# A change to a kernel

A Trainium2 kernel in raw Bass. Each change is traced through the code before it is run; then its result is given, and at the end why.

## The inputs

From the reference program:

~~~python
D_MODEL = 1024
BATCH = 1
SEQ = 512
DEPTH = 1
GRID_W = 64
CTX_LEN = 256
HEAD_DIM = 64
ATTN_HEADS = 8
ATTN_KV_HEADS = 2
GQA_GROUP = ATTN_HEADS // ATTN_KV_HEADS
RET_HEADS = 8
ATTN_WIDTH = ATTN_HEADS * HEAD_DIM
KV_WIDTH = ATTN_KV_HEADS * HEAD_DIM
RET_WIDTH = RET_HEADS * HEAD_DIM
MIX_WIDTH = ATTN_WIDTH + RET_WIDTH
IN_PROJ_WIDTH = ATTN_WIDTH + 2 * KV_WIDTH + 4 * RET_WIDTH
SPLITS = (ATTN_WIDTH, ATTN_WIDTH + KV_WIDTH, ATTN_WIDTH + 2 * KV_WIDTH,
          ATTN_WIDTH + 2 * KV_WIDTH + RET_WIDTH, ATTN_WIDTH + 2 * KV_WIDTH + 2 * RET_WIDTH,
          ATTN_WIDTH + 2 * KV_WIDTH + 3 * RET_WIDTH)
FFN_HIDDEN = -(-8 * D_MODEL // (3 * 256)) * 256
N_MOD = 6
QBLOCK = 128
RET_CHUNK = 128
ROPE_BASE = 10000.0
ATTN_SCALE = HEAD_DIM ** -0.5
EPS = 1e-6
N_MIXERS = 2
N_HY_LAYERS = (DEPTH + N_MIXERS - 1) // N_MIXERS
N_ML_LAYERS = DEPTH // N_MIXERS
SHORT_W = 3
HY_EMB_BANDS = 16
HY_EMB_DIM = 1 + 2 * HY_EMB_BANDS
HY_FILTER_WIDTH = 64
ML_HEADS = 4
def setup_inputs(seed=0):
    out = dict(first_inputs(seed))
    for name, value in second_inputs(seed + 1).items():
        if name != "x":
            out[name + "_2"] = value
    return out
def setup_inputs(seed=0):
    import zlib
    import numpy as np
    out = dict(_drawn_inputs(seed))
    spreads = {}
    factors = {'g_post_mix': 3.685,
     'g_pre_ffn': 2.929,
     'g_post_ffn': 3.753,
     'q_norm_g': 8.0,
     'k_norm_g': 8.0,
     'mod_b_2': 3.708,
     'norm_g_2': 8.0,
     'final_g_2': 19.845,
     'hy_b_in_2': 8.0,
     'hy_sc_b_2': 8.0,
     'hy_f_b1_2': 8.0,
     'hy_f_b2_2': 8.0,
     'hy_f_b3_2': 7.363,
     'hy_freq_2': 8.0,
     'hy_b_out_2': 200.0,
     'ffn_conv_b_2': 58.98}
    for name, (base, spread) in spreads.items():
        noise = np.random.default_rng([zlib.crc32(name.encode()), seed]).standard_normal(out[name].shape)
        drawn = base * np.exp(spread * noise) if base else spread * noise
        out[name] = jnp.asarray(drawn.astype(out[name].dtype))
    for name, factor in factors.items():
        out[name] = (out[name] * factor).astype(out[name].dtype)
    return out
~~~

## The kernel

This version passes the check below. Parts that the changes do not touch are left out, as marked.

~~~python
from contextlib import ExitStack
import numpy as np
import concourse.bass as bass
from concourse import mybir
F32 = mybir.dt.float32
F32R = mybir.dt.float32r
ALU = mybir.AluOpType
ACT = mybir.ActivationFunctionType
P = 128
D = 1024
KT = D // P
L = 512
LC = 256
LA = L + LC
# ... lines 15 to 44 left out
DERS = [("mod", 2 * MODU), ("mod2", MODU), ("a_mix", KT), ("a_ctx", KT), ("p_mix", KT), ("a_ffn", KT),
        ("p_ffn", KT), ("a_hy", KT), ("p_hy", KT), ("a_ffn2", KT), ("silu_c", 3 * KT), ("lg_f", 8), ("lg_b", 8),
# ... lines 47 to 55 left out
PHASES = [("mod_a", 16, U1, False), ("w_in", 22, U1, True), ("mod_b", 2 * MODU - 16, U1, False),
# ... lines 57 to 67 left out
class Own:
    def __init__(self, eng, sem):
        self.eng, self.sem, self.n, self.i, self.per = eng, sem, 0, None, 0
    def __call__(self, ins):
        ins.then_inc(self.sem, 1)
        self.n += 1
        self.eng.wait_ge(self.sem, self.n if self.i is None else self.base + self.i * self.per + (self.n - self.base))
# ... lines 75 to 82 left out
def build(nc, xT, ctxT, cols, mats, w, rope, dist, posT, fw, fwout, decay, fwd, inv, out):
    def sb(name, at, shape, dt=F32):
        return nc.alloc_sbuf_tensor_at(name, shape, dt, offset=BASE + at)
    with ExitStack() as stack:
# ... lines 87 to 100 left out
        X = sb("X", o_x, [P, KT, L])
# ... lines 102 to 108 left out
        Y = sb("Y", o_h, [P, KT, L])
# ... lines 110 to 113 left out
        rstdc = sb("rstdc", o_t + 16 * K, [P, LC])
        accc = sb("accc", o_t + 17 * K, [P, LC])
# ... lines 116 to 123 left out
        Hc = sb("Hc", o_r, [P, 2, KT, LC], F32R)
        Xc = sb("Xc", o_r + 16 * K, [P, KT, LC])
# ... lines 126 to 153 left out
        Ym = sb("Ym", o_r, [P, KT, L])
# ... lines 155 to 223 left out
        n_t = [sem("n_tD"), sem("n_tP")]
# ... lines 225 to 238 left out
                                              sem("h_cv"))
        h_tp = sem("h_tp")
        h_ct = sem("h_ct")
        h_cp = sem("h_cp")
        k_h, k_ab, k_hp, k_col, k_f, k_e, k_k = (sem("k_h"), sem("k_ab"), sem("k_hp"), sem("k_col"), sem("k_f"),
                                                 sem("k_e"), sem("k_k"))
        y_b, y_c, y_z, z_tr, z_n, z_f, z_e, z_b, z_q, z_y = (
            sem("y_b"), sem("y_c"), sem("y_z"), sem("z_tr"), sem("z_n"), sem("z_f"), sem("z_e"), sem("z_b"),
            sem("z_q"), sem("z_y"))
        i_mm, i_ev, i_val, i_hi, i_h = sem("i_mm"), sem("i_ev"), sem("i_val"), sem("i_hi"), sem("i_h")
        o_ev = sem("o_ev")
        z_p, z_w = sem("z_p"), sem("z_w")
        k_abs, k_sum, k_inv = sem("k_abs"), sem("k_sum"), sem("k_inv")
        m_lg, g_rs, g_val, g_gate = sem("m_lg"), sem("g_rs"), sem("g_val"), sem("g_gate")
        a_hi = sem("a_hi")
        block = stack.enter_context(nc.Block())
        NCTX = 10
        NV = 5
        NROPE = 13
        DVE_TAPS, POOL_TAPS = (0, 1, 2, 3, 5), (6, 7, 8)
        PE_SUMS = (3, 5)
        def totals(k):
            return len([j for j in range(k + 1) if j not in PE_SUMS])
        NH = {0: 0, 1: KT, 3: 2 * KT, 5: 3 * KT, 6: 4 * KT}
        NX = {2: 0, 4: KT}
        def last_tile(eng, k):
# ... lines 265 to 270 stand in the diff
            if t >= 4:
                k, kt = (t - 4) // KT, (t - 4) % KT
                eng.wait_ge(n_x if k in NX else n_h, (NX[k] if k in NX else NH[k]) + kt + 1)
        LAG = 2
        STEPS = 32 + LAG
        GN_BANK = (1, 2, 3, 6)
        def ret_steps(s):
            s -= LAG
            return range(s * 3 // 2, (s + 1) * 3 // 2) if s >= 0 else range(0)
        def mod_units(s):
            if not 0 <= s < 32:
                return range(0)
            first = 16 + 2 * s + 2 * ((s + 3) // 4)
            return range(first, first + (4 if s % 4 == 0 else 2))
        OFF_PE = (1, 4, 6, 9, 11, 14)
        ON_PE = [m for m in range(16) if m not in OFF_PE]
        MOD_A = len(ON_PE) + 2 * len(OFF_PE)
        @block.sync
        def _(sp):
            def load(name, i, dst_slot, src):
                sp.dma_start(wraw[:, dst_slot, 0:WIDTH[name]], src).then_inc(wload[dst_slot], 16)
            def load_static(name, i):
                g = START[name] + i
                if g >= RAW:
                    split, ordinal = KIND[g - RAW]
                    if split:
# ... lines 297 to 319 left out
            for i in range(RAW, 16):
                if i < RAW + 2:
                    k0 = (i - RAW) * (KT // 2)
                    sp.dma_start(X[:, k0:k0 + KT // 2, :], xT[:, k0:k0 + KT // 2]).then_inc(s_x, 16)
                if i == 8:
                    sp.dma_start(Xc[:, :, :], ctxT).then_inc(s_xc, 16)
                load_static("mod_a", i)
            for i in range(22):
                load_static("w_in", i)
# ... lines 329 to 360 left out
            for q in range(2):
                sp.wait_ge(n_fin[0], 3 * (q + 1))
                sp.wait_ge(n_fin[1], q + 1)
                sp.dma_start(out[:, 4 * q:4 * q + 4], Y[:, 4 * q:4 * q + 4, :]).then_inc(s_out, 16)
# ... lines 365 to 372 left out
        def split_lo(dve, name, i, r=None):
            o, g, n = ORD[name] + i, START[name] + i, WIDTH[name]
            k = 0 if r is None else r
            dve.wait_ge(w_hi, k * RAW + (o + 1))
            nc.vector.tensor_tensor(wsp[:, o % 2, 1, 0:n], wraw[:, g % RAW, 0:n],
                                    wsp[:, o % 2, 0, 0:n].bitcast(F32), ALU.subtract).then_inc(w_lo, 1)
        def split_matmuls(pe, o, psum, h, kts, wk0, first, last, ready=None):
            mm = None
            for kt in kts:
# ... lines 382 to 384 left out
                for a, b in ((0, 0), (0, 1), (1, 0)):
                    mm = nc.tensor.matmul(psum, wsp[:, o % 2, a, wk * P:(wk + 1) * P], h[:, b, kt, :],
                                          start=first and kt == kts[0] and (a, b) == (0, 0),
                                          stop=last and kt == kts[-1] and (a, b) == (1, 0))
            return mm
        def mod_a_multiply(eng, ops, e, i, which):
            m = OFF_PE[i]
            eng.wait_ge(wload[m % RAW], 16 * (m // RAW + 1))
# ... lines 393 to 397 left out
        def mod_multiply(eng, ops, m):
            g, e = START["mod_b"] + m - 16, (m - 16) % 2
            eng.wait_ge(wload[g % RAW], 16 * (g // RAW + 1))
# ... lines 401 to 406 left out
        def _(pe):
# ... lines 408 to 425 left out
            def total(k):
                pe.wait_ge(n_acc, KT * (k + 1))
                n = LC if k == 1 else L
# ... lines 429 to 438 left out
            def squares_total(k, kts=range(KT)):
                pe.wait_ge(n_rt, k)
                for kt in kts:
                    q = k * KT + kt
                    pe.wait_ge(n_sq, q + 1)
                    nc.tensor.matmul(PS[:, 6, :], ones[:, :], sqb[:, q % 2, :], start=kt == 0,
                                     stop=kt == KT - 1).then_inc(n_acc, 1)
# ... lines 446 to 463 left out
            def aux(n):
# ... lines 465 to 478 left out
                elif n < NV + NROPE:
# ... lines 480 to 484 left out
                    if n == NV or 10 <= n < 14:
                        mm = nc.tensor.matmul(PS[:, 5, :], bones[:, :], SQ[:, 0:L], start=True, stop=True)
                        if n == NV:
                            mm = nc.tensor.matmul(PS[:, 6, 0:LC], bones[:, :], SQ[:, L:LA], start=True, stop=True)
                        mm.then_inc(q_ss, 1)
            for n in range(22):
                pe.wait_ge(w_lo, ORD["w_in"] + n + 1)
                if n >= 2:
                    pe.wait_ge(q_ev, n - 1)
                mm = split_matmuls(pe, ORD["w_in"] + n, PS[:, n % 2, :], H, range(KT), 0, True, True,
                                   (n_h, 0) if n == 0 else None)
                if n < NCTX:
                    mm = split_matmuls(pe, ORD["w_in"] + n, PS[:, 2 + n % 2, 0:LC], Hc, range(KT), 0, True, True,
# ... lines 498 to 596 left out
            squares_total(3)
# ... lines 598 to 613 left out
                        if not first and u % 2 == 0:
                            pe.wait_ge(free, i * 2 + (base + u // 2 - 1))
                        k0 = u % 2 * FH
                        split_matmuls(pe, ORD[name] + u, PS[:, u // 2, :], hid, range(k0, k0 + FH), k0, u % 2 == 0,
                                      u % 2 == 1, (h_lo, base_h) if first and u < 2 else None).then_inc(w_done, 1)
                four(0, True)
                with pe.Fori(1, 4) as i:
                    four(i, False)
            pairs("ffn_in", 2 * KT, h_sl, 0, h_val, 0)
            down("ffn_out", 0, n_y, KT)
            total(4)
            pe.wait_ge(s_hyc, 32)
            def spectrum_part(a, cos_src, sin_src, c, f, b0):
                src = cos_src if a % 2 == 0 else sin_src
                for mt in range(2):
                    mm = nc.tensor.matmul(PS[:, b0 + a, :], fwdt[:, a, mt, f * P:(f + 1) * P],
                                          src[:, (a // 2) * 2 + mt, c * 512:(c + 1) * 512], start=mt == 0,
                                          stop=mt == 1)
                if cos_src is not sin_src and a == 1 and f == 0:
                    for mt in range(2):
                        mm = nc.tensor.matmul(PS[0:1, b0 + a, :], fwdt[:, a, mt, 0:1],
                                              cos_src[:, mt, c * 512:(c + 1) * 512], start=mt == 0, stop=mt == 1)
                return mm
            def spectrum(cos_src, sin_src, c, f, b0):
                for a in range(4):
                    mm = spectrum_part(a, cos_src, sin_src, c, f, b0)
# ... lines 640 to 646 stand in the diff
            squares_total(5, range(5, KT))
            filter_tile(4)
            pe.wait_ge(k_hp, 4)
            for a in range(4):
                mm = spectrum_part(a, HP, HM, 0, 0, 0)
                if a < 3:
                    filter_tile(5 + a)
            mm.then_inc(k_f, 1)
            for k in range(1, 4):
                if k == 1:
                    pe.wait_ge(n_rt, 6)
                    pe.wait_ge(k_ab, 8)
                else:
                    pe.wait_ge(k_hp, 8)
                    pe.wait_ge(k_k, k - 1)
                spectrum(HP, HM, k // 2, k % 2, 4 * (k % 2)).then_inc(k_f, 1)
            pe.wait_ge(k_sum, 8)
            pe.wait_ge(k_k, 3)
            for j in range(KT):
                mm = nc.tensor.matmul(PS[:, 0, j:j + 1], absum[:, j * P:(j + 1) * P], ones[:, 0:1],
                                      start=True, stop=True)
            mm.then_inc(k_col, 1)
            def hy_four(i, first):
                for u in range(4):
                    pe.wait_ge(w_lo, i * 4 + (ORD["hy_in"] + u + 1))
                    if first and u == 0:
# ... lines 673 to 708 left out
                pe.wait_ge(w_lo, ORD["hy_out"] + n + 1)
                if n >= 2:
                    pe.wait_ge(o_ev, n - 1)
                split_matmuls(pe, ORD["hy_out"] + n, PS[:, n % 2, :], H, range(KT), 0, True, True,
                              (i_h, 0) if n == 0 else None).then_inc(w_done, 1)
            total(6)
            pairs("up", 4 * KT, h_ct, 0, h_val, FT)
            down("down", FT, n_x, 3 * KT)
            total(7)
        @block.scalar
        def _(act):
            own = Own(act, s_act)
            SC = nc.scalar
            def root(k):
                if k in PE_SUMS:
                    act.wait_ge(n_acc, KT * (k + 1))
                else:
                    act.wait_ge(n_ss, totals(k))
                if k >= 2:
                    last_tile(act, k - 1)
                SC.activation(rtmp[:, :], PS[:, 6, :], ACT.Ln, bias=col("eps")).then_inc(n_rt, 1)
                act.wait_ge(n_rt, k + 1)
                SC.activation(rstd[:, :], rtmp[:, :], ACT.Exp, scale=-0.5).then_inc(n_rs, 1)
            def square(q, src, n=L):
                if q >= 2:
# ... lines 734 to 740 stand in the diff
                return dert[:, a:a + 1]
            def mod2_col(chunk, kt):
                return der("mod2", KT * chunk + kt)
            act.wait_ge(s_small, 80)
            SC.activation(der("silu_c", 0, 3 * KT), col("c", 0, 3 * KT), ACT.Silu).then_inc(silu_c, 1)
            SC.activation(der("lg_f", 0, 8), col("dec_f", 0, 8), ACT.Exp).then_inc(m_lg, 1)
            SC.activation(der("lg_b", 0, 8), col("dec_b", 0, 8), ACT.Exp).then_inc(m_lg, 1)
            for l in range(3):
                act.wait_ge(f_arg, l + 1)
                if l:
                    act.wait_ge(f_mm, l + 1)
                SC.activation((fh if l < 2 else feat)[:, :], fa[:, :], ACT.Sin).then_inc(f_sin, 1)
            act.wait_ge(s_x, 32)
            for kt in range(KT):
                square(kt, X[:, kt, :])
            act.wait_ge(s_xc, 16)
            for kt in range(KT):
                square(KT + kt, Xc[:, kt, :], LC)
            act.wait_ge(n_ss, 1)
            SC.activation(rtmp[:, :], PS[:, 6, :], ACT.Ln, bias=col("eps")).then_inc(n_rt, 1)
            act.wait_ge(n_ss, 2)
            SC.activation(accc[:, :], PS[:, 5, 0:LC], ACT.Ln, bias=col("eps")).then_inc(n_rt, 1)
            act.wait_ge(n_rt, 1)
            act.wait_ge(n_rt, 2)
            SC.activation(rstd[:, :], rtmp[:, :], ACT.Exp, scale=-0.5).then_inc(n_rs, 1)
            SC.activation(rstdc[:, :], accc[:, :], ACT.Exp, scale=-0.5).then_inc(n_rs, 1)
            split_hi(act, "w_in", 0)
            split_hi(act, "w_in", 1)
            for kt in range(KT):
                high(0, kt, H[:, 0, kt, :], mod_col(0, kt))
            for kt in range(KT):
                high(1, kt, Hc[:, 0, kt, :], mod_col(0, kt, 1), LC)
            def normed_head(n):
                return n == NV or 10 <= n < 14
            for n in range(22):
                act.wait_ge(w_done, ORD["w_in"] + n + 1)
                if n + 2 < 22:
                    split_hi(act, "w_in", n + 2)
                lat, ctx = PS[:, n % 2, :], PS[:, 2 + n % 2, 0:LC]
# ... lines 780 to 782 left out
                if normed_head(m):
                    act.wait_ge(q_ss, 1 if m == NV else m - 8)
                    if m == NV:
                        own(SC.activation(RT[:, L:LA], PS[:, 6, 0:LC], ACT.Sqrt, bias=col("eps")))
# ... lines 787 to 876 left out
            for n in range(8):
# ... lines 878 to 881 left out
                SC.activation(Ym[:, n, :], PS[:, n % 2, :], ACT.Copy).then_inc(n_y, 1)
            root(2)
            for kt in range(KT):
                act.wait_ge(n_x, kt + 1)
                square(3 * KT + kt, X[:, kt, :])
# ... lines 887 to 906 left out
                ffn_four(i, False, False)
            ffn_four(FT // 2 - 1, False, True)
            split_hi(act, "ffn_out", 0)
            split_hi(act, "ffn_out", 1)
            def down_four(i, last):
                for u in range(4):
                    act.wait_ge(w_done, i * 4 + (ORD["ffn_out"] + u + 1))
                    if not (last and u >= 2):
                        split_hi(act, "ffn_out", u + 2, i)
                    j = u // 2
                    if u % 2:
                        act.wait_ge(n_acc, i * 2 + (4 * KT + j - 1))
                        SC.activation(sqb[:, j, :], PS[:, j, :], ACT.Square).then_inc(n_sq, 1)
                        SC.activation(Y[:, i * 2 + j, :], PS[:, j, :], ACT.Copy).then_inc(n_y, 1)
            act.wait_ge(h_lo, FT)
            with act.Fori(0, 3) as i:
                down_four(i, False)
            down_four(3, True)
            root(4)
            def squares(kts):
                for kt in kts:
                    act.wait_ge(n_x, KT + kt + 1)
                    square(5 * KT + kt, X[:, kt, :])
            def absolute(j):
                act.wait_ge(k_hp, j + 1)
                if j >= 2:
# ... lines 933 to 939 stand in the diff
            squares(range(5, KT))
            root(5)
            absolute(2)
            absolute(3)
            split_hi(act, "hy_in", 0)
            split_hi(act, "hy_in", 1)
            for j in range(4, 8):
                absolute(j)
                for kt in (2 * j - 8, 2 * j - 7):
                    high(5, kt, H[:, 0, kt, :], mod2_col(0, kt))
            act.wait_ge(k_ab, 8)
            for k in range(4):
                act.wait_ge(k_f, k + 1)
                if k >= 2:
                    act.wait_ge(k_k, k - 1)
                own(SC.activation(kE[:, k % 2, 0, :], PS[:, 4 * (k % 2), :], ACT.Copy))
                SC.activation(kE[:, k % 2, 1, :], PS[:, 4 * (k % 2) + 1, :], ACT.Copy).then_inc(k_e, 1)
            act.wait_ge(y_c, 1)
            def hy_four(i, first, last):
                for u in range(4):
                    act.wait_ge(w_done, i * 4 + (ORD["hy_in"] + u + 1))
                    if not (last and u >= 2):
                        split_hi(act, "hy_in", u + 2, i)
                    if not first or u >= 2:
                        act.wait_ge(y_c, i * 4 + u)
                    SC.activation(cb_[:, u % 2, 1:L + 1], PS[:, u % 2, :], ACT.Identity,
# ... lines 966 to 998 left out
            for n in range(8):
# ... lines 1000 to 1006 left out
                if n:
                    act.wait_ge(n_x, 2 * KT + n)
                    square(6 * KT + n - 1, X[:, n - 1, :])
            act.wait_ge(n_x, 3 * KT)
            square(7 * KT - 1, X[:, KT - 1, :])
# ... lines 1012 to 1050 left out
            def last_four(i, last):
                for u in range(4):
                    act.wait_ge(w_done, i * 4 + (ORD["down"] + u + 1))
                    if not (last and u >= 2):
                        split_hi(act, "down", u + 2, i)
                    j = u // 2
                    if u % 2:
                        act.wait_ge(n_x, i * 2 + (3 * KT + j + 1))
                        act.wait_ge(n_acc, i * 2 + (7 * KT + j - 1))
                        SC.activation(sqb[:, j, :], X[:, i * 2 + j, :], ACT.Square).then_inc(n_sq, 1)
            with act.Fori(0, 3) as i:
                last_four(i, False)
            last_four(3, True)
            root(7)
        @block.gpsimd
        def _(pool):
            own = Own(pool, s_pool)
            PL = nc.gpsimd
            def sums(k, n=L, kts=range(KT)):
                for kt in kts:
                    q = k * KT + kt
                    pool.wait_ge(n_sq, q + 1)
                    if kt == 0:
                        if k >= 2:
                            pool.wait_ge(n_ss, totals(k - 1))
                        PL.tensor_copy(acc_of(k), sqb[:, q % 2, 0:n]).then_inc(n_acc, 1)
                    else:
                        pool.wait_ge(n_acc, q)
# ... lines 1079 to 1085 stand in the diff
                    PL.tensor_scalar(tb[:, t % 4, 0:n], tb[:, t % 4, 0:n], der(gain, kt), None,
                                     ALU.mult).then_inc(n_t[1], 1)
            def mod_a_product(i):
                if i:
                    pool.wait_ge(a_sum[1], i)
                mod_a_multiply(pool, PL, 1, i, 1)
                pool.wait_ge(a_pr[1], i + 1)
                pm = aprod[:, 1, :]
                own(PL.tensor_tensor(pm[:, 0:512], pm[:, 0:512], pm[:, 512:1024], ALU.add))
                own(PL.tensor_tensor(pm[:, 0:256], pm[:, 0:256], pm[:, 256:512], ALU.add))
                PL.tensor_tensor(asum[:, 2 * i + 1, :], pm[:, 0:128], pm[:, 128:256], ALU.add).then_inc(a_sum[1], 1)
            pool.wait_ge(silu_c, 1)
            for i in range(3):
                mod_a_product(i)
            sums(0)
            sums(1, LC)
            pool.wait_ge(m_gain, 1)
            scaled(0, X, "a_mix")
            scaled(1, Xc, "a_ctx", LC)
            def abs_sum(j):
                c, t, ab = j // 4, j % 4, aab[:, j % 2, :, :]
                cs = slice(c * 512, (c + 1) * 512)
                pool.wait_ge(k_abs, j + 1)
                if t == 0:
                    PL.tensor_tensor(absum[:, cs], ab[:, 0, :], ab[:, 1, :], ALU.add).then_inc(k_sum, 1)
                else:
# ... lines 1112 to 1128 left out
            pool.wait_ge(w_done, ORD["w_in"] + 22)
# ... lines 1130 to 1136 left out
            scaled(2, Ym, "p_mix")
            scaled(3, X, "a_ffn")
            sums(4)
            scaled(4, Y, "p_ffn")
            for j in range(4):
                abs_sum(j)
            scaled(5, X, "a_hy", L, range(0, 4))
            abs_sum(4)
            scaled(5, X, "a_hy", L, range(4, KT))
# ... lines 1146 to 1166 left out
            scaled(6, X, "a_ffn2")
# ... lines 1168 to 1174 left out
                        src = gb[:, j, dy:dy + ROWS, dx:dx + GRID_W]
                        wcol = der("taps", 9 * j + tap)
                        own(PL.tensor_tensor((cvt if n else cvb)[:, :, :], src,
                                             wcol.unsqueeze(2).to_broadcast([P, ROWS, GRID_W]), ALU.mult))
                        if n:
                            ins = PL.tensor_tensor(cvb[:, :, :], cvb[:, :, :], cvt[:, :, :], ALU.add)
                        if 0 < n < len(POOL_TAPS) - 1:
                            own(ins)
                    ins.then_inc(h_cp, 1)
            with pool.Fori(0, FT // 2) as i:
                own.enter(i, 4 * (len(POOL_TAPS) - 1))
                up_two(i)
            own.leave(FT // 2)
            sums(7)
            pool.wait_ge(n_rs, 8)
            for kt in (3, 7):
                own(PL.tensor_tensor(Y[:, kt, :], X[:, kt, :], rstd[:, :], ALU.mult))
                PL.tensor_scalar(Y[:, kt, :], Y[:, kt, :], col("g_final", kt), None, ALU.mult).then_inc(n_fin[1], 1)
        @block.vector
        def _(dve):
            own = Own(dve, s_dve)
            VE = nc.vector
            def stt(o, a, s, b, op0=ALU.mult, op1=ALU.add):
                return VE.scalar_tensor_tensor(out=o, in0=a, scalar=s, in1=b, op0=op0, op1=op1)
            def scaled(k, src, gain, kts, n=L):
# ... lines 1200 to 1206 stand in the diff
            def low(k, c, kt, h, shift, n=L):
                dve.wait_ge(n_hi, c + 1)
                stt(h[:, 1, kt, :], tb[:, kt % 4, 0:n], shift, h[:, 0, kt, :].bitcast(F32), ALU.add,
                    ALU.subtract).then_inc(n_h, 1)
# ... lines 1211 to 1223 stand in the diff
            def mod_a_product(i, which):
                if count[0]:
                    dve.wait_ge(a_sum[0], count[0])
                count[0] += 1
                mod_a_multiply(dve, VE, 0, i, which)
                dve.wait_ge(a_pr[0], count[0])
                VE.tensor_reduce(asum[:, 2 * i + which, :], aprod[:, 0, :].rearrange("p (k n) -> p n k", n=P),
                                 mybir.AxisListType.X, ALU.add).then_inc(a_sum[0], 1)
            dve.wait_ge(s_small, 80)
            dve.wait_ge(silu_c, 1)
            for l in range(3):
                mod_a_product(l, 0)
                dve.wait_ge(f_mm, l + 1)
                if l:
                    dve.wait_ge(f_sin, l)
                b = ("fb1", "fb2", "fb3")[l]
                own(VE.tensor_scalar(fa[:, :], PS[0:HYF, 6, :], colt[0:HYF, COL[b]:COL[b] + 1],
                                     colt[0:HYF, COL["freq"]:COL["freq"] + 1], ALU.add, ALU.mult))
                own(VE.tensor_scalar(fk[:, :], fa[:, :], float(1 / TWO_PI), MAGIC, ALU.mult, ALU.add))
                own(VE.tensor_scalar(fk[:, :], fk[:, :], MAGIC, None, ALU.subtract))
                for part in (PI_A, PI_B, PI_C):
                    own(stt(fa[:, :], fk[:, :], -part, fa[:, :]))
                VE.tensor_scalar(fa[:, :], fa[:, :], PI_SAFE, -PI_SAFE, ALU.min, ALU.max).then_inc(f_arg, 1)
            for i in range(3, len(OFF_PE)):
                for which in range(2):
                    mod_a_product(i, which)
            own(VE.tensor_tensor(centre[:, :], ident[:, :], bones[:, :], ALU.subtract))
            dve.wait_ge(m_lg, 2)
            for name in ("lg_f", "lg_b"):
                own(VE.tensor_scalar(der(name, 0, 8), der(name, 0, 8), -1.0, None, ALU.mult))
            def mod_pair(chunk, which):
                a = DER["mod"] + 2 * KT * chunk + which
                return dert[:, a:a + 2 * KT - 1:2]
            def mod_col(chunk, kt, which=0):
                a = DER["mod"] + 2 * (KT * chunk + kt) + which
                return dert[:, a:a + 1]
            def mod2_col(chunk, kt):
                return der("mod2", KT * chunk + kt)
            dve.wait_ge(mod_done, MOD_A)
            VE.tensor_tensor(der("mod", 0, 32), PS[:, 7, 0:32], col("b_mod", 0, 32), ALU.add).then_inc(m_cols, 1)
            dve.wait_ge(m_cols, 1)
            own(stt(der("a_mix", 0, KT), mod_pair(1, 0), 1.0, col("g_pre_mix", 0, KT), ALU.add, ALU.mult))
# ... lines 1266 to 1275 stand in the diff
            for n in range(22):
                if n + 2 < 22:
                    split_lo(dve, "w_in", n + 2)
                m = n - 1
                if 0 <= m < NV:
                    dve.wait_ge(v_tr, m + 1)
                    VE.tensor_copy(V[:, :, m * P:(m + 1) * P],
                                   PS[:, 6:8, :].rearrange("p a b -> p (a b)")[:, 0:LA].rearrange(
                                       "p (t d) -> p t d", d=P)).then_inc(v_ev, 1)
                elif NV <= m < NV + NROPE:
                    normed_q = m == NV or 10 <= m < 14
                    dst = (KA[:, 0:L] if m == NV else KR[:, m - 6, 0:L] if m < 10 else QA[:, m - 10, :] if m < 14
                           else QR[:, m - 14, :])
                    dve.wait_ge(q_sw, m - NV + 1)
                    if m > NV:
                        dve.wait_ge(q_done, m - NV)
                    own(VE.tensor_tensor(RM[:, :], RU[:, m % 2, 0:L], ropet[:, 0, :], ALU.mult))
                    own(VE.tensor_tensor(dst, PS[:, 4, :], ropet[:, 1, :], ALU.mult))
                    if not normed_q:
                        VE.tensor_tensor(dst, dst, RM[:, :], ALU.add).then_inc(q_done, 1)
                        continue
                    own(VE.tensor_tensor(dst, dst, RM[:, :], ALU.add))
                    dve.wait_ge(q_rt, 1 if m == NV else m - 8)
                    w_ = LA if m == NV else L
                    own(VE.reciprocal(RT[:, 0:w_], RT[:, 0:w_]))
# ... lines 1301 to 1318 left out
            def mod_sum(m):
# ... lines 1320 to 1322 left out
                VE.tensor_reduce(msum[:, m % 8, :], mprod[:, 0, :].rearrange("p (k n) -> p n k", n=P),
                                 mybir.AxisListType.X, ALU.add).then_inc(m_sum[0], 1)
# ... lines 1325 to 1336 left out
            for s in range(STEPS):
# ... lines 1338 to 1341 left out
                if s < 32:
                    dve.wait_ge(a_s, s + 1)
                    own(VE.tensor_reduce(mxr[:, s % 2:s % 2 + 1],
                                         PS[:, 0:2, :].rearrange("p a b -> p (a b)")[:, 0:LA],
                                         mybir.AxisListType.X, ALU.max))
# ... lines 1347 to 1350 left out
                if s == 0:
                    dve.wait_ge(s_dist, 16)
                    decay_arg(0)
                    dve.wait_ge(w_done, ORD["w_in"] + 22)
# ... lines 1355 to 1369 left out
                    decay_arg(s // 4 + 1)
                if s and s % 8 == 0:
                    dve.wait_ge(a_hi, s // 8)
                    VE.tensor_tensor(H[:, 1, s // 8 - 1, :], PS[:, 4, :], H[:, 0, s // 8 - 1, :].bitcast(F32),
                                     ALU.subtract).then_inc(a_o, 1)
                if s > LAG and (s - LAG) % 8 == 0:
                    gn_gate((s - LAG) // 8 - 1)
            split_lo(dve, "w_out", 0)
            split_lo(dve, "w_out", 1)
            gn_gate(3)
            for t in range(3):
                gn_scale(t)
            for t in range(3):
                gn_low(t)
            gn_scale(3)
            gn_low(3)
            dve.wait_ge(mod_done, MOD_A + 2 * MODU - 16)
            own(VE.tensor_tensor(dert[:, DER["mod"] + 32:DER["mod"] + 95:2], PS[:, 7, 32:95:2],
                                 colt[:, COL["b_mod"] + 32:COL["b_mod"] + 95:2], ALU.add))
            own(VE.tensor_tensor(der("mod2", 0, MODU), PS[:, 7, 96:96 + MODU], col("b_mod2", 0, MODU), ALU.add))
            own(VE.tensor_tensor(der("p_mix", 0, KT), mod_pair(2, 0), col("g_post_mix", 0, KT), ALU.mult))
            own(stt(der("a_ffn", 0, KT), mod_pair(4, 0), 1.0, col("g_pre_ffn", 0, KT), ALU.add, ALU.mult))
            own(VE.tensor_tensor(der("p_ffn", 0, KT), mod_pair(5, 0), col("g_post_ffn", 0, KT), ALU.mult))
            own(stt(der("a_hy", 0, KT), der("mod2", KT, KT), 1.0, col("g_hy", 0, KT), ALU.add, ALU.mult))
            own(VE.tensor_tensor(der("p_hy", 0, KT), der("mod2", 2 * KT, KT), col("hy_b_out", 0, KT), ALU.mult))
            stt(der("a_ffn2", 0, KT), der("mod2", 4 * KT, KT), 1.0, col("g_ffn2", 0, KT), ALU.add,
# ... lines 1396 to 1404 stand in the diff
            lows(3, 2 * KT, H, lambda kt: mod_col(3, kt), X, "a_ffn", range(4, KT))
            def ffn_four(i, first, last):
                for u in range(4):
                    if not (last and u >= 2):
                        split_lo(dve, "ffn_in", u + 2, i)
                    j = u // 2
                    if u % 2:
                        dve.wait_ge(w_done, i * 4 + (ORD["ffn_in"] + u + 1))
                        dve.wait_ge(h_sl, i * 2 + (j + 1))
                        if not first or u == 3:
                            dve.wait_ge(h_lo, i * 2 + j)
                        VE.tensor_tensor(hv[:, j, :], PS[:, u, :], sl[:, j, :], ALU.mult).then_inc(h_val, 1)
                        dve.wait_ge(h_hi, i * 2 + (j + 1))
                        VE.tensor_tensor(hid[:, 1, i * 2 + j, :], hv[:, j, :], hid[:, 0, i * 2 + j, :].bitcast(F32),
                                         ALU.subtract).then_inc(h_lo, 1)
            ffn_four(0, True, False)
            with dve.Fori(1, FT // 2 - 1) as i:
                ffn_four(i, False, False)
            ffn_four(FT // 2 - 1, False, True)
            for n in range(2):
                split_lo(dve, "ffn_out", n)
            with dve.Fori(0, 3) as i:
                for u in range(4):
                    split_lo(dve, "ffn_out", u + 2, i)
            for n in range(14, 16):
                split_lo(dve, "ffn_out", n)
            def filters(j):
                c, t = j // 4, j % 4
                cs = slice(c * 512, (c + 1) * 512)
                dve.wait_ge(s_dec[t], 16 * (c + 1))
                dve.wait_ge(k_h, j + 1)
                if j >= 2:
                    dve.wait_ge(k_hp, j - 1)
                    dve.wait_ge(k_abs, j - 1)
                own(VE.tensor_tensor(fA[:, j % 2, :], PS[:, 4, :], dect[:, t, :], ALU.mult))
                VE.tensor_tensor(fB[:, j % 2, :], PS[:, 5, :], dect[:, t, :], ALU.mult).then_inc(k_ab, 1)
                dve.wait_ge(k_ab, j + 1)
                if t == 0:
                    own(VE.memset(fB[0:1, j % 2, :], 0.0))
                own(VE.tensor_tensor(HP[:, t, cs], fA[:, j % 2, :], fB[:, j % 2, :], ALU.add))
                VE.tensor_tensor(HM[:, t, cs], fA[:, j % 2, :], fB[:, j % 2, :], ALU.subtract).then_inc(k_hp, 1)
# ... lines 1446 to 1461 stand in the diff
            lows_5(range(4, KT))
            for k in range(4):
                c, f, b = k // 2, k % 2, 4 * (k % 2) + 2
                dve.wait_ge(k_e, k + 1)
                if k == 2:
                    dve.wait_ge(k_sum, 8)
                ke = kE[:, k % 2, :, :]
                for part in range(2):
                    own(VE.tensor_tensor(KS[:, c, f, part, :], ke[:, part, :], PS[:, b + part, :], ALU.add))
                own(VE.tensor_tensor(KS[:, c, f, 2, :], ke[:, 0, :], PS[:, b, :], ALU.subtract))
                VE.tensor_tensor(KS[:, c, f, 3, :], ke[:, 1, :], PS[:, b + 1, :], ALU.subtract).then_inc(k_k, 1)
            dve.wait_ge(k_col, 1)
            VE.reciprocal(der("inv_norm", 0, KT), PS[:, 0, 0:KT]).then_inc(k_inv, 1)
            dve.wait_ge(n_h, 4 * KT)
            VE.memset(cb_[:, :, 0:L + 2:L + 1], 0.0).then_inc(y_c, 1)
            def hy_four(i, gated, last):
                for u in range(4):
                    if not (last and u >= 2):
                        split_lo(dve, "hy_in", u + 2, i)
                    dve.wait_ge(y_b, i * 4 + (u + 1))
                    j = u // 2
                    def hcol(name, per, tap):
                        return colt[:, bass.ds(i * (4 * per) + (COL[name] + per * u + tap), 1)]
                    if gated:
                        dst = x1c[:, :] if u % 2 == 0 else ca[:, 1, :]
                    else:
# ... lines 1488 to 1535 left out
                    dve.wait_ge(z_w, k + 1)
                    own(VE.tensor_copy(kk[0:1, 1, :], row[:, 0, :]))
                    last = VE.tensor_copy(kk[0:1, 3, :], row[:, 1, :])
                else:
                    own(last)
                    dve.wait_ge(z_w, k + 1)
                    last = VE.tensor_copy(row[:, 0, 0:1], row[:, 1, 0:1])
                last.then_inc(z_y, 1)
                dve.wait_ge(z_y, k + 1)
            def inv_low(j):
                dve.wait_ge(i_hi, j + 1)
                VE.tensor_tensor(H[:, 1, j, :], yv[:, j % 2, :], H[:, 0, j, :].bitcast(F32),
                                 ALU.subtract).then_inc(i_h, 1)
            for j in range(KT):
                dve.wait_ge(i_ev, j + 1)
                own(stt(yt[:, j % 2, :], Z[:, j, :], col("hy_bias", j), yt[:, j % 2, :]))
                if j >= 2:
                    dve.wait_ge(i_h, j - 1)
                VE.tensor_tensor(yv[:, j % 2, :], yt[:, j % 2, :], X0[:, j, :], ALU.mult).then_inc(i_val, 1)
                if j:
                    inv_low(j - 1)
            inv_low(KT - 1)
            split_lo(dve, "hy_out", 0)
            split_lo(dve, "hy_out", 1)
            for n in range(8):
                if n + 2 < 8:
# ... lines 1562 to 1568 stand in the diff
            dve.wait_ge(n_h, 5 * KT)
            VE.memset(gb[:, :, :, :], 0.0).then_inc(h_cv, 1)
            def up_low(i, j):
                dve.wait_ge(h_hi, i * 2 + (FT + j + 1))
                VE.tensor_tensor(hid[:, 1, i * 2 + j, :], hv[:, j % 2, :], hid[:, 0, i * 2 + j, :].bitcast(F32),
                                 ALU.subtract).then_inc(h_lo, 1)
            def up_four(i, first, last):
                for u in range(4):
                    if not (last and u >= 2):
                        split_lo(dve, "up", u + 2, i)
                    j = u // 2
                    if u % 2 == 0:
                        dve.wait_ge(h_g, i * 2 + (j + 1))
                        dve.wait_ge(h_tp, i * 2 + (j + 1))
                        dve.wait_ge(h_ct, i * 2 + (j + 1))
                        for tap in DVE_TAPS:
                            dy, dx = tap // 3, tap % 3
                            own(stt(cva[:, j, :, :], gb[:, j, dy:dy + ROWS, dx:dx + GRID_W],
                                    der("taps", 9 * j + tap), cva[:, j, :, :]))
                        if not (first and u == 0):
                            up_low(i, j - 1)
                    else:
                        dve.wait_ge(h_cp, i * 2 + (j + 1))
                        VE.tensor_tensor(cva[:, j, :, :], cva[:, j, :, :], cvb[:, :, :], ALU.add).then_inc(h_cv, 1)
                        dve.wait_ge(w_done, i * 4 + (ORD["up"] + u + 1))
                        dve.wait_ge(h_sl, i * 2 + (FT + j + 1))
# ... lines 1595 to 1604 left out
            split_lo(dve, "down", 0)
            split_lo(dve, "down", 1)
            def last_four(i, last):
                for u in range(4):
                    if not (last and u >= 2):
                        split_lo(dve, "down", u + 2, i)
                    j = u // 2
                    if u % 2:
                        dve.wait_ge(w_done, i * 4 + (ORD["down"] + u + 1))
                        stt(X[:, i * 2 + j, :], PS[:, j, :],
                            dert[:, bass.ds(i * 2 + (DER["mod2"] + 5 * KT + j), 1)],
                            X[:, i * 2 + j, :]).then_inc(n_x, 1)
# ... lines 1617 to 1620 left out
            for kt in (0, 1, 2, 4, 5, 6):
                stt(Y[:, kt, :], X[:, kt, :], col("g_final", kt), rstd[:, :], ALU.mult, ALU.mult).then_inc(n_fin[0], 1)
# ... lines 1623 to 1675 left out
def kernel(**a):
# ... lines 1677 to 1680 left out
    w_in = a["w_in"][0]
    w_in = np.concatenate([w_in[:, heads], w_in[:, 512:]], 1)
# ... lines 1683 to 1691 left out
    weights = dict(
        mod_a=mod1[:16], mod_b=np.concatenate([mod1[16:], units(a["mod_w_2"][0])]), w_in=units(w_in, order),
# ... lines 1694 to 1735 left out
~~~

## The check

Each version is built for the chip and then run in the instruction-level simulator with its race detector on. The run must end, and the outputs must be finite and agree with the reference within bounds. A version can fail by a data race, a semaphore race, a deadlock, NaN or inf, wrong values, a read of memory that it has not written, or a refusal by the build. The simulator fills memory that was never written with NaN and refuses most reads of bytes that still belong to an earlier tile.

## Change 1, to the kernel above

~~~diff
--- before.py
+++ after.py
@@ -265,6 +265,11 @@
             eng.wait_ge(n_x if k in NX else n_h, (NX[k] if k in NX else NH[k]) + KT)
         def root_of(k):
             return rstdc[:, :] if k == 1 else rstd[:, :]
+        def wait_tile(eng, k, kt):
+            if kt % 4 == 3:
+                eng.wait_ge(n_t[1], 2 * k + kt // 4 + 1)
+            else:
+                eng.wait_ge(n_t[0], 6 * k + kt - kt // 4 + 1)
         def acc_of(k):
             return accc[:, :] if k == 1 else acc[:, :]
         def wait_buffer(eng, t):
@@ -640,7 +645,7 @@
                 return mm
             filter_tile(0)
             filter_tile(1)
-            squares_total(5, range(0, 2))
+            squares_total(5, range(0, 1, 2))
             filter_tile(2)
             squares_total(5, range(2, 5))
             filter_tile(3)
@@ -734,7 +739,7 @@
                     act.wait_ge(n_acc, q - 1)
                 SC.activation(sqb[:, q % 2, 0:n], src, ACT.Square).then_inc(n_sq, 1)
             def high(k, kt, dst, shift, n=L):
-                act.wait_ge(n_t[kt % 2], (k * KT + kt) // 2 + 1)
+                wait_tile(act, k, kt)
                 SC.activation(dst, tb[:, (k * KT + kt) % 4, 0:n], ACT.Identity, bias=shift).then_inc(n_hi, 1)
             def mod_col(chunk, kt, which=0):
                 a = DER["mod"] + 2 * (KT * chunk + kt) + which
@@ -933,7 +938,7 @@
                     act.wait_ge(k_sum, j - 1)
                 own(SC.activation(aab[:, j % 2, 0, :], fA[:, j % 2, :], ACT.Abs))
                 SC.activation(aab[:, j % 2, 1, :], fB[:, j % 2, :], ACT.Abs).then_inc(k_abs, 1)
-            squares(range(0, 2))
+            squares(range(0, 1, 2))
             absolute(0)
             squares(range(2, 5))
             absolute(1)
@@ -1079,7 +1084,7 @@
                         PL.tensor_tensor(acc_of(k), acc_of(k), sqb[:, q % 2, 0:n], ALU.add).then_inc(n_acc, 1)
             def scaled(k, src, gain, n=L, kts=range(KT)):
                 pool.wait_ge(n_rs, k + 1)
-                for kt in [kt for kt in kts if kt % 2]:
+                for kt in [kt for kt in kts if kt % 4 == 3]:
                     t = k * KT + kt
                     wait_buffer(pool, t)
                     own(PL.tensor_tensor(tb[:, t % 4, 0:n], src[:, kt, 0:n], root_of(k), ALU.mult))
@@ -1200,7 +1205,7 @@
                 for kt in kts:
                     if kt == 0:
                         dve.wait_ge(n_rs, k + 1)
-                    if kt < KT:
+                    if kt < KT and kt % 4 < 3:
                         wait_buffer(dve, k * KT + kt)
                         stt(tb[:, kt % 4, 0:n], src[:, kt, 0:n], der(gain, kt), root_of(k), ALU.mult,
                             ALU.mult).then_inc(n_t[0], 1)
@@ -1211,13 +1216,13 @@
             def lows(k, c0, h, shift, src, gain, kts=range(KT), n=L):
                 for kt in kts:
                     low(k, c0 + kt, kt, h, shift(kt), n)
-                    if kt % 2:
+                    if kt:
                         scaled(k, src, gain, [kt + 3], n)
             def residuals(k, src, gain, kts=range(KT)):
                 for kt in kts:
-                    dve.wait_ge(n_t[kt % 2], (k * KT + kt) // 2 + 1)
+                    wait_tile(dve, k, kt)
                     VE.tensor_tensor(X[:, kt, :], X[:, kt, :], tb[:, kt % 4, :], ALU.add).then_inc(n_x, 1)
-                    if kt % 2:
+                    if kt:
                         scaled(k, src, gain, [kt + 3])
             own(VE.memset(der("one"), 1.0))
             count = [0]
@@ -1266,10 +1271,10 @@
             stt(der("a_ctx", 0, KT), mod_pair(1, 1), 1.0, col("g_pre_mix", 0, KT), ALU.add,
                 ALU.mult).then_inc(m_gain, 1)
             dve.wait_ge(m_gain, 1)
-            scaled(0, X, "a_mix", (0, 2))
+            scaled(0, X, "a_mix", (0, 1, 2))
+            split_lo(dve, "w_in", 0)
             lows(0, 0, H, lambda kt: mod_col(0, kt), X, "a_mix")
-            split_lo(dve, "w_in", 0)
-            scaled(1, Xc, "a_ctx", (0, 2), LC)
+            scaled(1, Xc, "a_ctx", (0, 1, 2), LC)
             split_lo(dve, "w_in", 1)
             lows(1, KT, Hc, lambda kt: mod_col(0, kt, 1), Xc, "a_ctx", n=LC)
             dve.wait_ge(s_rope, 16)
@@ -1396,9 +1401,9 @@
                 ALU.mult).then_inc(m_gain, 1)
             for n in range(2, 8):
                 split_lo(dve, "w_out", n)
-            scaled(2, Ym, "p_mix", (0, 2))
+            scaled(2, Ym, "p_mix", (0, 1, 2))
             residuals(2, Ym, "p_mix")
-            scaled(3, X, "a_ffn", (0, 2))
+            scaled(3, X, "a_ffn", (0, 1, 2))
             split_lo(dve, "ffn_in", 0)
             lows(3, 2 * KT, H, lambda kt: mod_col(3, kt), X, "a_ffn", range(0, 4))
             split_lo(dve, "ffn_in", 1)
@@ -1446,16 +1451,16 @@
             def lows_5(kts):
                 lows(5, 3 * KT, H, lambda kt: mod2_col(0, kt), X, "a_hy", kts)
             filters(0)
-            scaled(4, Y, "p_ffn", (0, 2))
-            for j, kts in ((1, range(0, 2)), (2, range(2, 5)), (3, range(5, KT))):
+            scaled(4, Y, "p_ffn", (0, 1, 2))
+            for j, kts in ((1, range(0, 1, 2)), (2, range(2, 5)), (3, range(5, KT))):
                 residuals(4, Y, "p_ffn", kts)
                 filters(j)
             filters(4)
             split_lo(dve, "hy_in", 0)
             split_lo(dve, "hy_in", 1)
-            scaled(5, X, "a_hy", (0, 2))
+            scaled(5, X, "a_hy", (0, 1, 2))
             filters(5)
-            lows_5(range(0, 2))
+            lows_5(range(0, 1, 2))
             filters(6)
             lows_5(range(2, 4))
             filters(7)
@@ -1562,7 +1567,7 @@
                     split_lo(dve, "hy_out", n + 2)
                 dve.wait_ge(o_ev, n + 1)
                 VE.tensor_tensor(X[:, n, :], X[:, n, :], hyt[:, n % 2, :], ALU.add).then_inc(n_x, 1)
-            scaled(6, X, "a_ffn2", (0, 2))
+            scaled(6, X, "a_ffn2", (0, 1, 2))
             split_lo(dve, "up", 0)
             split_lo(dve, "up", 1)
             lows(6, 4 * KT, H, lambda kt: mod2_col(3, kt), X, "a_ffn2")
~~~

### Trace

1. The hunks, in order.
- New `wait_tile`: n_t[1] counts tiles with kt % 4 == 3 (two per k), and n_t[0] counts the other six.
- PE: `squares_total(5, range(0, 2))` becomes `range(0, 1, 2)`. It touches sqb, PS bank 6, n_sq and n_acc.
- ACT `high`: waits through `wait_tile`; reads tb.
- ACT: `squares(range(0, 2))` becomes `range(0, 1, 2)`. It touches X, sqb, n_x and n_sq.
- Pool `scaled`: only kt 3 and 7; tb slot 3, n_t[1].
- DVE `scaled`: kt % 4 < 3; tb slots 0 to 2, n_t[0].
- `lows`/`residuals`: `if kt:` and `wait_tile`.
- DVE call sites: the prefetch `(0, 2)` becomes `(0, 1, 2)` for k = 0 to 6, and `split_lo(dve, "w_in", 0)` moves ahead of `lows(0, ...)`.
- DVE k = 4 and 5: `range(0, 2)` becomes `range(0, 1, 2)` in the residuals list and in `lows_5`.

2. Does `wait_tile` match the new division of tiles? For k=0, DVE produces 0, 1, 2, 4, 5, 6. The formula `6 * k + kt - kt // 4 + 1` gives 1, 2, 3, 4, 5, 6. Pool produces 3 and 7, and `2 * k + kt // 4 + 1` gives 1 and 2. For k=4 the bases are 24 and 8. The formulas are exact provided every DVE tile is issued in ascending order.

3. Are all DVE tiles issued where the kts are complete? The prefetch issues 0, 1, 2. In `lows`, kt=1 issues tile 4, kt=2 issues 5, kt=3 issues 6. kt=4 asks for 7, which `kt % 4 < 3` refuses, and kt ≥ 5 asks for 8 and up, which `kt < KT` refuses. So each of the six is issued once and in order.

4. Is slot reuse safe in that scheme? Tile 4 goes into slot 0 after `wait_buffer(dve, t)`, whose printed tail waits n_h (or n_x) for tile t-4, i.e. kt=0 consumed. For `lows`, `low` has itself waited `n_hi`, so ACT's read of that slot is also past. Pool's tile 7 waits for the consumption of tile 3. Across k, k=1 tile 1 is t=9, t-4=5, needing n_h ≥ 6, which the whole of `lows(0, ...)` has supplied. This closes.

5. Does moving `split_lo(dve, "w_in", 0)` before `lows(0, ...)` lock anything? It waits `w_hi` for unit 0. ACT issues `split_hi(act, "w_in", 0)` after the two Exp instructions for rstd and rstdc and before any `high`. Those need n_ss 2, fed by Pool's `sums(0)` and `sums(1, LC)`, which stand ahead of Pool's `scaled`. None of the printed waits on that path is on `lows`. The body of `split_hi` is left out; no cycle shows in the printed lines.

6. k = 2 and 3. `residuals(2, Ym, "p_mix")` walks 0 to 7 and leaves n_x at 8. `lows(3, ...)` runs `range(0, 4)` then `range(4, KT)`, so kt=1, 2, 3 each fire and issue 4, 5, 6. The totals after k=3 are n_t[0] = 24 and n_t[1] = 8. No loss up to here.

7. k = 4. `range(0, 1, 2)` has start 0, stop 1, step 2, so it yields only 0. The DVE list is therefore [0], then [2, 3, 4], then [5, 6, 7]. Is kt=1 handled elsewhere? No other call of `residuals(4, ...)` is printed, and the original range covered 0 and 1. Tile 1 of k=4 is never added to X, and the `scaled(k, src, gain, [kt + 3])` belonging to kt=1, which would produce tile 4, is never issued.

8. Run the counts on DVE. `scaled(4, Y, "p_ffn", (0, 1, 2))`: n_t[0] = 27.
- kt=0: wait 25, n_x = 9; no prefetch.
- kt=2: wait 27 met, n_x = 10; `scaled [5]`: t=37, t-4=33 means k=4 kt=1, needing n_x ≥ 10, met; n_t[0] = 28.
- kt=3: n_t[1] ≥ 9 from Pool's tile 3; n_x = 11; `scaled [6]`: needs n_x ≥ 11, met; n_t[0] = 29.
- kt=4: wait 24 + 4 - 1 + 1 = 28, met by tile 5's increment; it adds tb slot 0, still holding tile 0. The value is wrong; n_x = 12.
- kt=5: wait 29, met; n_x = 13.
- kt=6: wait 24 + 6 - 1 + 1 = 30.
Only 29 increments exist, and the next producer of n_t[0] is `scaled(5, ...)`, later in DVE's own program. DVE stops for ever here, if it gets this far past `filters(1)` and `filters(2)`.

9. Can `filters(2)` be reached? It waits `k_abs` ≥ 1, from `absolute(0)`, which ACT issues straight after squares kt=0. That square needs n_x ≥ 9, already supplied. The wait is met. `filter_tile` is left out, so the order in which DVE gets there relative to PE is not fully visible, but no later point can supply the missing tile.

10. ACT and PE over k = 5 squares. ACT kt=0 gives n_sq = 41, and PE kt=0 (`wait_ge(n_sq, q + 1)` = 41) gives n_acc = 41. ACT kt=2: n_x ≥ 11 met; q=42, with the visible `act.wait_ge(n_acc, q - 1)` = 41 met; n_sq = 42. PE kt=2 waits n_sq ≥ 43. ACT kt=3 has q=43 and waits n_acc ≥ 42, which is PE's kt=2. Each waits for the other. Part of the body of `square` is left out, so this rests on its visible wait; independently, ACT's kt=7 needs n_x ≥ 16 while residuals can supply at most 15.

11. Does a race come before the stall? Slot 1 is overwritten by tile 5 with tile 1 unread, by the same engine, after its own wait at kt=2 for n_t[0] ≥ 27, which covers tile 1's write. Pool's tile 7 in slot 3 waits n_x ≥ 12, after residual 3 (n_x = 11) has read it. ACT's squares of kt=0 and 2 wait n_x counts that come after those residuals. The same single engine raises n_x and n_t[0]. No unordered pair appears. The stale add of kt=4 is finite and never reaches `out`, because the run does not end.

12. Operands: DVE's additional tiles use the same `stt` form on SBUF tiles; Pool's remaining ones keep their form. Nothing new in legality or space.

13. Weighing. The division of tiles is consistent. The narrowed ranges drop kt=1 for k = 4 and 5. The first certain consequence is a hang: DVE waits for n_t[0] ≥ 30 with 29 available, and ACT and PE wait on each other over n_sq 43 and n_acc 42. The wrong addend at kt=4 ranks below, as no output with it is delivered. The forecast is a deadlock.

Verdict before the run: it deadlocks (chance of passing: 2 in 100).

### Result

The version deadlocked.

~~~text
DeadlockException: Deadlock detected!
simulate(): machine quiescent with 28 timeline(s) still parked — deadlock:
  Core 0: DVE waits for an instruction of its own.
  The program has branches, so an instruction said to be still to come may never run.
  Core 0: DVE is stuck at I-8411 (TensorTensor, kernel.py:1224): n_tD (Sem144) is 29 and must be >= 30. DVE I-8444 (TensorScalarPtr, kernel.py:1203) would add 1, but comes 18 instructions after this wait, on the same engine; 10 more instructions would add to it.
  Core 0: SP is stuck at I-413 (DMACopy, kernel.py:358): k_ab (Sem189) is 3 and must be 
~~~

## Trying a fix

Steps 7 and 8 found this: DVE's `n_tD` is 29 and must be >= 30 because `range(0, 1, 2)` omits kt=1. SP's `k_ab` at 3 follows; its line is cut. The same slip starves PE, ACT and `lows_5`; all four ranges must yield 0 and 1.

~~~diff
--- before.py
+++ after.py
@@ -646,5 +646,5 @@
             filter_tile(0)
             filter_tile(1)
-            squares_total(5, range(0, 1, 2))
+            squares_total(5, range(0, 2))
             filter_tile(2)
             squares_total(5, range(2, 5))
@@ -939,5 +939,5 @@
                 own(SC.activation(aab[:, j % 2, 0, :], fA[:, j % 2, :], ACT.Abs))
                 SC.activation(aab[:, j % 2, 1, :], fB[:, j % 2, :], ACT.Abs).then_inc(k_abs, 1)
-            squares(range(0, 1, 2))
+            squares(range(0, 2))
             absolute(0)
             squares(range(2, 5))
@@ -1453,5 +1453,5 @@
             filters(0)
             scaled(4, Y, "p_ffn", (0, 1, 2))
-            for j, kts in ((1, range(0, 1, 2)), (2, range(2, 5)), (3, range(5, KT))):
+            for j, kts in ((1, range(0, 2)), (2, range(2, 5)), (3, range(5, KT))):
                 residuals(4, Y, "p_ffn", kts)
                 filters(j)
@@ -1461,5 +1461,5 @@
             scaled(5, X, "a_hy", (0, 1, 2))
             filters(5)
-            lows_5(range(0, 1, 2))
+            lows_5(range(0, 2))
             filters(6)
             lows_5(range(2, 4))
~~~

With kt=1 back, k=4 issues tile 4 before tile 5, so `n_t[0]` reaches 30 and `n_x` 16; squares and `lows_5` again cover eight tiles. The prefetch `(0, 1, 2)` and the six-to-two division stay. The remaining risk is a second fault in the k=5 interleaving with `absolute` and `abs_sum`, or in left-out waits that the stall hid. The printed waits there close without a cycle, so a pass is likely. Chance of passing: 91 in 100.

The patched version passed the check.

The run confirms the repair: the patched version ends with correct outputs, and the second fault that the forecast allowed for in the left-out waits did not appear. It was not run on a chip. The patch cures the fault and adds no order; the `(0, 1, 2)` prefetch and the three-to-one division of tiles stay. The four hunks ran together, so none is proven alone. The printed lines show no further place to mend.

## Why change 1 failed

The deciding rule comes from the code: a wait for a count is met only if enough increments can come without the waiting engine first passing that wait. Before the change, `range(0, 2)` in these four places covered kt=0 and kt=1, so every tile was produced and consumed.

A chip would hang too (not run): the Trainium skill's page on debugging hangs lists unsatisfiable semaphore waits as a cause.

The trace in hindsight. Steps 7 and 8 decided it, and the run of the patched version agrees. A remark in step 10 is false: it says that part of the body of `square` is left out, but its remaining lines, `act.wait_ge(n_acc, q - 1)` under `if q >= 2:` and the Square itself, stand in the diff of change 1. Step 10's mutual wait of ACT and PE therefore rests on printed waits, though the printed part of the message does not show it. Step 9's doubt is settled: k_ab at 3 fits DVE having passed `filters(2)` and stopped before `filters(3)`. Step 5 left the body of `split_hi` unseen; DVE passing that point settles it for this run. The stale addend at kt=4 in step 8 is real in the failing version; the patched version has no such fault, since tile 4 is issued at kt=1.

To carry over. When a change rewrites the range of a loop whose iterations raise a counted semaphore or issue later tiles, expand each range by hand. For each wait on that semaphore, compare the count it asks for with the increments that can come without that wait being passed first.
